# A change to a kernel

A Trainium2 kernel in raw Bass. Each change is traced through the code before it is run; then its result is given, and at the end why.

## The inputs

From the reference program:

~~~python
D_MODEL = 1024
BATCH = 1
SEQ = 1024
DEPTH = 2
DEC_BATCH = 8
DEC_SEQ = 4
PAST_LEN = 1024
PAGE_SIZE = 128
N_MIXERS = 2
EXPAND = 2
BRANCH_W = EXPAND * D_MODEL
CONV_WIDTH = 31
HEAD_DIM = 64
VAL_DIM = 2 * HEAD_DIM
N_HEADS = BRANCH_W // VAL_DIM
N_KV_HEADS = N_HEADS // 4
GROUP = N_HEADS // N_KV_HEADS
Q_W = N_HEADS * 2 * HEAD_DIM
KV_W = N_KV_HEADS * 2 * HEAD_DIM
ROT_DIM = HEAD_DIM // 4
ROPE_THETA = 500000.0
BLOCK_Q = 128
RMS_EPS = 1e-6
LN_EPS = 1e-5
SCALE = HEAD_DIM ** -0.5
N_CONV_LAYERS = (DEPTH + N_MIXERS - 1) // N_MIXERS
N_ATTN_LAYERS = DEPTH // N_MIXERS
kernel_name = 'hybrid_conformer_conv_diff_attn_step'
_drawn_inputs = setup_inputs
def setup_inputs(seed: int = 0) -> dict:
    key = jax.random.key(seed)
    ks = jax.random.split(key, 24)
    f32 = jnp.float32
    nrm = lambda k, shape, s: s * jax.random.normal(k, shape, f32)
    n_pages = PAST_LEN // PAGE_SIZE
    n_phys = (DEC_BATCH * n_pages * 5) // 4
    page_table = jax.random.permutation(ks[5], n_phys)[:DEC_BATCH * n_pages]
    page_table = page_table.reshape(DEC_BATCH, n_pages).astype(jnp.int32)
    return {
        'x_prompt': nrm(ks[0], (BATCH, SEQ, D_MODEL), 1.0),
        'x_sample': nrm(ks[1], (DEC_BATCH, DEC_SEQ, D_MODEL), 1.0),
        'state_conv': nrm(ks[2], (N_CONV_LAYERS, DEC_BATCH, CONV_WIDTH - 1, BRANCH_W), 0.5),
        'cache_k': nrm(ks[3], (N_ATTN_LAYERS, n_phys, PAGE_SIZE, N_KV_HEADS, 2 * HEAD_DIM), 1.0),
        'cache_v': nrm(ks[4], (N_ATTN_LAYERS, n_phys, PAGE_SIZE, N_KV_HEADS, VAL_DIM), 1.0),
        'page_table': page_table,
        'norm_g': 1.0 + nrm(ks[6], (DEPTH, D_MODEL), 0.02),
        'final_norm_g': 1.0 + nrm(ks[7], (D_MODEL,), 0.02),
        'conv_w_in': nrm(ks[8], (N_CONV_LAYERS, D_MODEL, 3 * BRANCH_W), D_MODEL ** -0.5),
        'conv_dw_w': nrm(ks[9], (N_CONV_LAYERS, CONV_WIDTH, BRANCH_W), CONV_WIDTH ** -0.5),
        'conv_dw_b': nrm(ks[10], (N_CONV_LAYERS, BRANCH_W), 0.01),
        'conv_ln_g': 1.0 + nrm(ks[11], (N_CONV_LAYERS, BRANCH_W), 0.02),
        'conv_ln_b': nrm(ks[12], (N_CONV_LAYERS, BRANCH_W), 0.01),
        'conv_w_out': nrm(ks[13], (N_CONV_LAYERS, BRANCH_W, D_MODEL), BRANCH_W ** -0.5),
        'attn_w_in': nrm(ks[14], (N_ATTN_LAYERS, D_MODEL, Q_W + 2 * KV_W + BRANCH_W), D_MODEL ** -0.5),
        'attn_lambda_q1': nrm(ks[15], (N_ATTN_LAYERS, HEAD_DIM), 0.1),
        'attn_lambda_k1': nrm(ks[16], (N_ATTN_LAYERS, HEAD_DIM), 0.1),
        'attn_lambda_q2': nrm(ks[17], (N_ATTN_LAYERS, HEAD_DIM), 0.1),
        'attn_lambda_k2': nrm(ks[18], (N_ATTN_LAYERS, HEAD_DIM), 0.1),
        'attn_subln_g': 1.0 + nrm(ks[19], (N_ATTN_LAYERS, VAL_DIM), 0.02),
        'attn_w_out': nrm(ks[20], (N_ATTN_LAYERS, BRANCH_W, D_MODEL), BRANCH_W ** -0.5),
    }
def setup_inputs(seed=0):
    import zlib
    import numpy as np
    out = dict(_drawn_inputs(seed))
    spreads = {}
    factors = {'final_norm_g': 2.861,
     'conv_dw_b': 6.337,
     'conv_ln_g': 5.872,
     'conv_ln_b': 8.0,
     'attn_lambda_q1': 2.691,
     'attn_lambda_k1': 3.695,
     'attn_lambda_q2': 2.873,
     'attn_lambda_k2': 5.814,
     'attn_subln_g': 8.0}
    for name, (base, spread) in spreads.items():
        noise = np.random.default_rng([zlib.crc32(name.encode()), seed]).standard_normal(out[name].shape)
        drawn = base * np.exp(spread * noise) if base else spread * noise
        out[name] = __import__('jax').numpy.asarray(drawn.astype(out[name].dtype))
    for name, factor in factors.items():
        out[name] = (out[name] * factor).astype(out[name].dtype)
    return out
~~~

## The kernel

This version passes the check below. Parts that the changes do not touch are left out, as marked.

~~~python
from contextlib import ExitStack
import math
import numpy as np
import concourse.bass as bass
from concourse import mybir
F32 = mybir.dt.float32
F32R = mybir.dt.float32r
BF16 = mybir.dt.bfloat16
I32 = mybir.dt.int32
ALU = mybir.AluOpType
ACT = mybir.ActivationFunctionType
AX = mybir.AxisListType
P = 128
D = 1024
KD = D // P
NP_TOK, NB, NT = 1024, 8, 4
NS_TOK = NB * NT
T = NP_TOK + NS_TOK
CH = T // 3
E = 2048
JT = E // P
# ... lines 22 to 24 left out
NG, GH = 4, 4
# ... lines 26 to 30 left out
QT = NP_TOK // P
# ... lines 32 to 56 left out
        self.sem, self.n, self.off = sem, 0, 0
# ... lines 58 to 69 left out
    half = ROT // 2
# ... lines 71 to 89 left out
def build(nc, a, o):
    ctx = ExitStack()
    with ctx:
        def sem(name):
            return ctx.enter_context(nc.semaphore(name))
        base = (nc.sbuf_base + 31) // 32 * 32
        cursor = [base]
        def place(name, shape, dt=F32, at=None):
            size = (int(np.prod(shape[1:])) * 4 + 31) // 32 * 32
            if at is None:
                at = cursor
            t = nc.alloc_sbuf_tensor_at(name, list(shape), dt, offset=at[0])
            at[0] += size
            return t
# ... lines 104 to 114 left out
        eps_rms, eps_ln, neglam, subg, rowcoef = (misc[:, i:i + 1] for i in range(5))
# ... lines 116 to 122 left out
        def slot(n):
            return [slots0 + n * SLOT]
        ps = nc.alloc_psum_tensor("ps", [P, 8, 512], F32)
# ... lines 126 to 141 left out
        gate_d = [scratch("gate0", [JT, P, T]), scratch("gate1", [JT, P, T])]
        q_d = scratch("q_rot", [JT, P, T])
# ... lines 144 to 161 left out
        def make_hi(act, n, s, turn, reused=True, used=None):
# ... lines 163 to 165 left out
            act.activation(whi[s][:, :, :], raw[s][:, :, :], ACT.Copy).then_inc(w_hi, 1)
        def make_lo(pool, n, s):
            pool.wait_ge(w_hi, n + 1)
            pool.tensor_tensor(wlo[s][:, :, :], raw[s][:, :, :], whi[s][:, :, :].bitcast(F32),
                               ALU.subtract).then_inc(w_lo, 1)
        def make_hi_ahead(act, n, d, turn):
            act.wait_ge(raw_in[d], turn * 16)
            act.activation(whi2[d][:, :, :], raw[d][:, :, :], ACT.Copy).then_inc(w_hi, 1)
        def make_lo_ahead(pool, n, d):
            pool.wait_ge(w_hi, n + 1)
            pool.tensor_tensor(wlo2[d][:, :, :], raw[d][:, :, :], whi2[d][:, :, :].bitcast(F32),
                               ALU.subtract).then_inc(w_lo, 1)
# ... lines 178 to 193 left out
        def column_sums(pe, src, bank, start=True, stop=True, col=0):
# ... lines 195 to 200 left out
        def spread(pe, cols9, bank, p0=P - NS_TOK):
# ... lines 202 to 235 left out
        def norm_add(pool, nm, k, first):
            pool.wait_ge(nm.sq_ready, nm.t - KD + k + 1)
            if first:
                pool.tensor_scalar(ssum[:, :], sq[:, :], 1.0, 1.0, ALU.mult, ALU.mult).then_inc(nm.sum_ready, 1)
# ... lines 240 to 258 left out
        def lo_part(engine, nm, k):
            engine.wait_ge(nm.hi_ready, nm.t + k + 1)
            engine.tensor_tensor(Hlo[:, k, :], nm.nh[k % 4][:, :], Hhi[:, k, :].bitcast(F32),
                                 ALU.subtract).then_inc(nm.lo(k)[0], 1)
        def norm_dve(dve, nm, gcol):
            for k in range(KD):
# ... lines 265 to 267 left out
                dve.scalar_tensor_tensor(out=nm.nh[k % 4][:, :], in0=Y[:, k, :], scalar=cols[:, gcol + k:gcol + k + 1],
                                         in1=spread_out(3), op0=ALU.mult, op1=ALU.mult).then_inc(nm.h_ready, 1)
# ... lines 270 to 273 left out
        def norm_act(act, nm):
            for k in range(KD):
                act.wait_ge(nm.h_ready, nm.t + k + 1)
                act.activation(Hhi[:, k, :], nm.nh[k % 4][:, :], ACT.Copy).then_inc(nm.hi_ready, 1)
# ... lines 278 to 293 left out
        at = slot(46)
# ... lines 295 to 300 left out
        at = slot(32)
# ... lines 302 to 373 left out
        def setup_act(act):
# ... lines 375 to 388 left out
            act.activation(cols[:, :], ps[:, 6, 0:N_COLS], ACT.Copy).then_inc(cols_ready, 1)
        def taps_act(act):
            act.wait_ge(dw_turned, 1)
            act.activation(dww[:, :, :], ps[:, 7, 0:JT * TAPS].rearrange("p (j k) -> p j k", j=JT),
                           ACT.Copy).then_inc(dw_ready, 1)
# ... lines 394 to 420 left out
        def lambda_dve(dve):
# ... lines 422 to 443 left out
            dve.scalar_tensor_tensor(out=rowcoef, in0=cc[:, 1:2], scalar=neglam, in1=cc[:, 0:1],
                                     op0=ALU.mult, op1=ALU.add).then_inc(dve_step.sem, dve_step.up())
# ... lines 446 to 461 left out
        at = slot(47)
# ... lines 463 to 468 left out
        at = [slot(32)[0] + 29952]
# ... lines 470 to 558 left out
        def out_proj_sp(sp, op, n0, w, res, nxt, loaded=0):
# ... lines 560 to 592 left out
        with nc.Block() as block:
            @block.sync
            def _(sp):
# ... lines 596 to 598 left out
                def spill(g):
                    sp.wait_ge(sg_done, g + 1)
                    sp.dma_start(gate_d[0][g], sg[:, :]).then_inc(sg_out, 16)
                def load_gate(j):
                    sp.wait_ge(sg_out, 16 * (j + 1))
                    sp.dma_start(sgl[j % 4][:, :], gate_d[0][j]).then_inc(sgl_in[j % 4], 16)
# ... lines 605 to 701 left out
            def _(act):
# ... lines 703 to 715 left out
                n_done = [0]
# ... lines 717 to 730 left out
                def sample_window(j):
# ... lines 732 to 735 left out
                    act.activation(win[:, :, PAD:WIN], U[j % 2][:, PAD + NP_TOK:PAD + T].rearrange(
                        "p (b t) -> p b t", b=NB), ACT.Copy).then_inc(win_ready, 1)
                    act.activation(us[j % 2][:, 526:527], U[j % 2][:, PAD + NP_TOK - 1:PAD + NP_TOK], ACT.Copy)
                    act.activation(tails[:, j, :], U[j % 2][:, NP_TOK:PAD + T], ACT.Copy).then_inc(tails_ready, 1)
# ... lines 740 to 755 left out
                def copy_a(j):
# ... lines 757 to 760 left out
                    act.activation(acc_a[:, :], acc[0], ACT.Copy).then_inc(a_copied, 1)
# ... lines 762 to 776 left out
                act.activation(lsmp[:, :], ps[:, 0, CH:CH + 2 * NS_TOK], ACT.Copy).then_inc(ln_act, 1)
# ... lines 778 to 792 left out
                def gated_hi(j):
                    act.wait_ge(p_ready, j + 1)
                    act.activation(Ghi[:, j, :], tt[j % 5][:, :], ACT.Copy).then_inc(ghi_ready, 1)
# ... lines 796 to 808 left out
            def _(pool):
# ... lines 810 to 812 left out
                n_done = [0]
# ... lines 814 to 847 left out
            def _(dve):
# ... lines 849 to 866 left out
                def gated(j):
# ... lines 868 to 872 left out
                    dve.tensor_tensor(chunks(U[j % 2][:, PAD:PAD + T]), pset(n % 2), chunks(sigb[:, :]),
                                      ALU.mult).then_inc(u_done, 1)
# ... lines 875 to 881 left out
                def tap_a(j, i):
# ... lines 883 to 888 left out
                    else:
                        dve.wait_ge(a_tap, NE * j + i)
                        dve.scalar_tensor_tensor(out=acc[0][:, 0:n], in0=uk, scalar=wk, in1=acc[0][:, 0:n],
                                                 op0=ALU.mult, op1=ALU.add).then_inc(a_tap, 1)
                def tap_b(j, i):
                    uk, wk = U[j % 2][:, 1 + 2 * i:1 + 2 * i + 2 * HALF - 1:2], dww[:, j, 2 * i + 1:2 * i + 2]
                    if i == 0:
                        dve.wait_ge(conv_out, 2 * j)
                        dve.tensor_scalar(acc[1], uk, wk, None, ALU.mult).then_inc(b_tap, 1)
                    else:
                        dve.wait_ge(b_tap, NO * j + i)
                        dve.scalar_tensor_tensor(out=acc[1], in0=uk, scalar=wk, in1=acc[1],
                                                 op0=ALU.mult, op1=ALU.add).then_inc(b_tap, 1)
# ... lines 902 to 913 left out
                def sample_products(j):
# ... lines 915 to 917 left out
                    dve.tensor_tensor(smp[:, :, :, :].rearrange("p b t k -> p (b t) k"), windows,
                                      w_j.to_broadcast([P, NS_TOK, TAPS]), ALU.mult).then_inc(samples, 1)
# ... lines 920 to 964 left out
                dve.tensor_scalar(lmean[:, :], ps[:, 6, 0:NXT], 1.0 / E, None, ALU.mult).then_inc(ln_dve, 1)
                dve.wait_ge(ln_dve, 1)
                dve.tensor_tensor(lroot[:, :], lmean[:, :], lmean[:, :], ALU.mult).then_inc(ln_dve, 1)
                dve.wait_ge(ln_dve, 2)
                dve.scalar_tensor_tensor(out=lroot[:, :], in0=ps[:, 6, 16:16 + NXT], scalar=1.0 / E, in1=lroot[:, :],
                                         op0=ALU.mult, op1=ALU.subtract).then_inc(ln_dve, 1)
# ... lines 971 to 975 left out
                dve.tensor_tensor(lmean[:, :], lmean[:, :], lroot[:, :], ALU.mult).then_inc(ln_dve, 1)
                dve.wait_ge(ln_act, ACT_SAMPLES)
                csmp = C[:, :, NP_TOK:T]
                dve.tensor_tensor(csmp, csmp, lsmp[:, 0:NS_TOK].rearrange("p (o n) -> p o n", o=1).to_broadcast(
                    [P, JT, NS_TOK]), ALU.mult).then_inc(ln_dve, 1)
                dve.wait_ge(ln_dve, DVE_SCALED)
                dve.tensor_tensor(csmp, csmp, lsmp[:, NS_TOK:2 * NS_TOK].rearrange("p (o n) -> p o n", o=1).to_broadcast(
                    [P, JT, NS_TOK]), ALU.subtract).then_inc(ln_dve, 1)
                spread_ps = ps[:, 6:8, :].rearrange("p b n -> p (b n)")
                dve.wait_ge(ln_pe, PE_RSTD)
                for j in range(JT):
                    dve.tensor_tensor(C[:, j, 0:NP_TOK], C[:, j, 0:NP_TOK], spread_ps, ALU.mult).then_inc(c_scaled, 1)
                dve.wait_ge(ln_pe, PE_SHIFT)
                def shifted(j):
                    dve.tensor_tensor(C[:, j, 0:NP_TOK], C[:, j, 0:NP_TOK], spread_ps, ALU.subtract).then_inc(z_ready, 1)
                def gate(j):
                    dve.wait_ge(silu_ready, j + 1)
                    dve.wait_ge(sgl_in[j % 4], 16 * (j // 4 + 1))
                    dve.tensor_tensor(tt[j % 5][:, :], tt[j % 5][:, :], sgl[j % 4][:, :], ALU.mult).then_inc(p_ready, 1)
# ... lines 995 to 1010 left out
        at = slot(26)
# ... lines 1012 to 1029 left out
        def spill_gate(sp, i, s):
            sp.wait_ge(sga_done, 2 * i + s + 1)
            sp.dma_start(gate_d[1][2 * i + s], sga[s][:, :]).then_inc(sga_out[s], 16)
# ... lines 1033 to 1041 left out
        def turn_rows_last(pe, v):
# ... lines 1043 to 1050 left out
            pe.transpose(ps[0:NS_TOK, 6, 0:P], qs[s][:, NP_TOK:T], ident).then_inc(rows_turned, 1)
        def rows_evac(act, v, last=False):
# ... lines 1053 to 1055 left out
            for part in range(3):
                act.wait_ge(rows_turned, 3 * (v - JT) + part + 1)
                if part < 2:
                    act.activation(rows[s][:, 4 * part:4 * part + 4, :],
                                   ps[:, 6 + part, :].rearrange("p (t e) -> p t e", t=4), ACT.Copy
                                   ).then_inc(rows_ready, 1)
                else:
                    b = 6 if last else 3 * (1 - s) + 1
                    act.activation(rows[s][0:NS_TOK, QT, :], ps[0:NS_TOK, b, 0:P], ACT.Copy
                                   ).then_inc(rows_ready, 1)
        OG = place("OG", [P, JT, T], F32, slot(16))
        kraw = place("kraw", [P, NP_TOK], F32, slot(32))
        vraw = place("vraw", [P, QT, P], F32, slot(33))
        khi = place("khi", [P, NP_TOK], F32R, slot(34))
# ... lines 1070 to 1078 stand in the diff
        p1_at, wide_at = [at[0]], slot(44)
        at = slot(0)
        aThi = [place("aThi0", [P, 4, 512], F32R, at), place("aThi1", [P, 8, 512], F32R, at)]
# ... lines 1082 to 1086 left out
        stats = place("stats", [P, GH * QT, 20], F32, at)
        p1 = [place("p1_0", [P, 5 * P], F32, p1_at), place("p1_1", [P, 6 * P], F32, wide_at),
              place("p1_2", [P, NP_TOK], F32, [raw_at[0]]), place("p1_3", [P, NP_TOK], F32, [raw_at[1]])]
        p0_at = [p1_at, wide_at, at, at, at, at, at, slot(46)]
        p0 = [place(f"p0_{i}", [P, (i + 1) * P], F32, p0_at[i]) for i in range(QT)]
# ... lines 1092 to 1116 stand in the diff
                keys = slice(512 * part, 512 * part + 512)
                act.activation(khi[:, keys], kraw[:, keys], ACT.Copy).then_inc(kvhi_ready, 1)
        def k_lo(dve, g, part):
            keys = slice(512 * part, 512 * part + 512)
            dve.wait_ge(kvhi_ready, 3 * g + part + 1)
            dve.tensor_tensor(klo[:, keys], kraw[:, keys], khi[:, keys].bitcast(F32), ALU.subtract).then_inc(k_ready, 1)
# ... lines 1123 to 1129 stand in the diff
            def _(sp):
                sp.dma_start(cos[:, :], a["c_cos"]).then_inc(consts_in, 16)
                sp.dma_start(sin[:, :], a["c_sin"]).then_inc(consts_in, 16)
                def store_q(j, s):
                    sp.wait_ge(qr_ready, j + 1)
                    sp.dma_start(q_d[j], qr[s][:, :]).then_inc(qr_out[s], 16)
# ... lines 1136 to 1145 left out
                with sp.Fori(1, JT // 2) as i:
# ... lines 1147 to 1163 left out
                def gate(i, last):
                    for s in range(2):
                        if not last:
# ... lines 1167 to 1173 left out
                with sp.Fori(1, JT // 2 - 1) as i:
                    gate(i, False)
                for s in range(2):
# ... lines 1177 to 1184 stand in the diff
                    sp.wait_ge(sga_out[s], 16 * JT // 2)
                sp.wait_ge(res_out[1], 16)
            @block.tensor
            def _(pe):
# ... lines 1189 to 1191 left out
                with pe.Fori(1, JT // 2) as i:
# ... lines 1193 to 1196 left out
                def turn_rows(v):
# ... lines 1198 to 1211 left out
                    pe.transpose(ps[0:NS_TOK, b, 0:P], src[:, NP_TOK:T], ident).then_inc(rows_turned, 1)
# ... lines 1213 to 1224 left out
                with pe.Fori(1, JT // 2) as i:
# ... lines 1226 to 1230 left out
            def _(act):
                def copy_out(u, s, turn, first=False, scale=1.0):
# ... lines 1233 to 1236 left out
                    act.activation(chunks(qs[s][:, :]), pset(s), ACT.Copy, scale=scale).then_inc(qs_ready, 1)
# ... lines 1238 to 1244 left out
                for u in range(JT, NQK):
# ... lines 1246 to 1251 left out
                    act.activation(chunks(qs[s][:, :]), pset(s), ACT.Copy).then_inc(qs_ready, 1)
# ... lines 1253 to 1270 left out
            def _(pool):
                norm_pool(pool, norms[1])
                pool.wait_ge(consts_in, 48)
                def rot(u, s, first=False):
# ... lines 1275 to 1278 left out
                    pool.tensor_tensor(qc[s][:, :], qs[s][:, :], cos[:, :], ALU.mult).then_inc(qc_ready, 1)
                rot(0, 0, True)
                rot(1, 1, True)
                with pool.Fori(1, JT // 2) as i:
# ... lines 1283 to 1286 left out
                with pool.Fori(NR // 2, (NQK + JT) // 2) as i:
# ... lines 1288 to 1291 left out
            def _(dve):
# ... lines 1293 to 1296 left out
                def rot(u, s, out_turn):
                    dve.wait_ge(swap_in[s], out_turn * 4 + 64)
                    dve.tensor_tensor(rsn[s][:, :], qw[s][:, :], sin[:, :], ALU.mult).then_inc(rs_ready, 1)
# ... lines 1300 to 1303 left out
                with dve.Fori(0, JT // 2) as i:
# ... lines 1305 to 1315 left out
        def page_number(sp, b, page):
            return sp.value_load(ptab[0:1, bass.ds(b * PAGES + page, 1)], min_val=0, max_val=n_phys - 1)
        def load_keys(sp, b, s, free=None):
            for page in range(PAGES):
# ... lines 1320 to 1322 left out
                sp.dma_start(kpage[s][:, page, :], a["cache_k"][0][bass.ds(n, 1)].rearrange(
                    "o p g e -> (o p) (g e)")).then_inc(keys_in[s], 16)
        NX = GH * QT
        LAG = 6
        UNITS = 12
# ... lines 1328 to 1334 stand in the diff
        N_NM, N_RUN, N_E, N_SA, N_ES, N_SB, N_S, N_LAM, N_T0, N_R1, N_U = 0, 4, 6, 7, 10, 11, 14, 15, 16, 17, 19
        S_STEP = 4
        def due(y, top, steps):
            return [(j, steps[y - UNITS * j]) for j in range(min(y, top - 1) // UNITS + 1) if y - UNITS * j in steps]
# ... lines 1339 to 1363 left out
            return 2 * x + wides(x)
        with nc.Block() as block:
# ... lines 1366 to 1372 stand in the diff
                        if j == 0 and not last:
                            sp.wait_ge(k_ready, 2 * g + 2)
                            load_k(sp, g + 1)
# ... lines 1376 to 1383 stand in the diff
                sp.wait_ge(lam_in, 80)
                load_keys(sp, 0, 0, free=(s_done, 2 * NU * NG))
            @block.tensor
            def _(pe):
                def scores(g, x, n):
# ... lines 1389 to 1392 left out
                    if i == 0:
                        pe.wait_ge(qlo_ready, GH * g + j + 1)
# ... lines 1395 to 1398 left out
                    for m, (ql, kr) in enumerate(((qhi, khi), (qhi, klo), (qlo, khi))):
# ... lines 1400 to 1409 left out
                def turn(g, y):
# ... lines 1411 to 1413 left out
                    if tg >= 2:
                        pe.wait_ge(lo_done, NU * g + tg - 1)
# ... lines 1416 to 1418 left out
                    mm.then_inc(tg_done, 1)
                def values(g, j, half, blocks):
                    nb = 4 + 4 * half
                    if blocks[0] == 0:
                        if half == 0:
                            pe.wait_ge(v_ready, g + j // GH + 1)
                        pe.wait_ge(lo_done, NU * g + UNITS * j + (4 if half == 0 else UNITS - 1))
                        if j >= 1:
                            pe.wait_ge(ssq_done, 2 * (GH * g + j - 1) + half + 1)
                    if half == 1 and blocks[0] == 4:
                        pe.wait_ge(lo_done, NU * g + UNITS * j + UNITS)
# ... lines 1430 to 1433 left out
                                           start=b == 0 and n == 0, stop=b == nb - 1 and n == 2)
                    if blocks[-1] == nb - 1:
# ... lines 1436 to 1441 stand in the diff
                    mm.then_inc(n_done, 1)
                def step(g, y, top):
                    late = y % NU == 0
                    if y < top and not late:
                        scores(g, *tile_of(y))
                    if 0 <= y - LAG < top:
                        turn(g, y - LAG)
                    for h, part in due(y, top, VALUES):
                        values(g, h, *part)
                    if y < top and late:
                        scores(g, *tile_of(y))
                    for h, half in due(y, top, TOTALS):
# ... lines 1454 to 1457 left out
                with pe.Fori(0, NG - 1) as g:
                    for y in range(PRE, NU + PRE):
                        step(g, y, 2 * NU)
                for y in range(PRE, NU + TAIL):
                    step(NG - 1, y, NU)
# ... lines 1463 to 1472 stand in the diff
                    act.wait_ge(s_done, 2 * NU * g - 2 * (1 - part))
                    act.activation(khi[:, keys], kraw[:, keys], ACT.Copy).then_inc(kvhi_ready, 1)
                def v_hi(g):
                    act.wait_ge(vraw_in, 16 * (g + 1))
                    act.wait_ge(pv_done, 2 * GH * g)
                    act.activation(vhi[:, :, :], vraw[:, :, :], ACT.Copy).then_inc(kvhi_ready, 1)
                def exp(g, x, n, c):
                    if n == 0:
                        act.wait_ge(mx_done, 2 * NU * g + 2 * unit_of(x, n) + c + 1)
                    else:
                        act.wait_ge(run_done, 4 * GH * g + wides(x) + 1)
                    if n == 0 and c == 0 and x >= QT:
                        act.wait_ge(tg_done, NU * g + tgroups(x - QT)[-1][0] + 1)
# ... lines 1486 to 1496 left out
                def hi(g, y):
# ... lines 1498 to 1501 left out
                    if j >= 1 and i % 4 == 0 and n == 0:
                        act.wait_ge(pv_done, 2 * (GH * g + j - 1) + half + 1)
                    act.wait_ge(tg_done, NU * g + tg + 1)
                    act.activation(aThi[half][:, b0:b0 + nb, (i % 4) * P:(i % 4 + 1) * P],
                                   ps[:, 4 + tg % 2, 0:nb * P].rearrange("p (b n) -> p b n", b=nb),
                                   ACT.Copy).then_inc(hi_done, 1)
# ... lines 1508 to 1515 stand in the diff
                    act.activation(ssq[:, bass.ds(QT * (GH * g + j) + 4 * half, 4)], ps[:, 6 + half, 0:4], ACT.Copy
                                   ).then_inc(ssq_done, 1)
                def step(g, y, top):
                    j = y // UNITS
                    if y in (NU - 1, NU) and top > NU:
                        k_hi(g + 1, y - NU + 1)
                    if 0 <= y - LAG < top:
                        hi(g, y - LAG)
                    if y < top:
# ... lines 1525 to 1529 left out
                    if y % NU == NEW_VALUES and y < top:
                        v_hi(g + y // NU)
                    if y % UNITS == NEXT_Q and UNITS * (j + 1) < top:
                        q_hi(g, j + 1)
                    for h, half in due(y, top, OUTPUTS):
                        output(g, h, half)
                    for h, half in due(y, top, SUMS):
                        sums(g, h, half)
                act.activation(identb[:, :], ident, ACT.Copy).then_inc(consts_r, 1)
                act.activation(causalb[:, :], causal, ACT.Copy).then_inc(consts_r, 1)
                for y in range(PRE):
                    step(0, y, NU)
                with act.Fori(0, NG - 1) as g:
# ... lines 1543 to 1547 left out
            def _(dve):
# ... lines 1549 to 1563 left out
                def coefficients(g, x):
# ... lines 1565 to 1567 left out
                    if wide:
                        dve.wait_ge(weight_done, 8 * GH * g + 2 * wides(x) + 2)
                        step_up(dve.tensor_reduce(stat(x, N_ES, 2, 2), stat_pairs(x, N_E), AX.X, ALU.mult))
# ... lines 1571 to 1573 left out
                    dve.tensor_reduce(stat(x, N_T0), stat(x, N_S, 2), AX.X, ALU.mult).then_inc(rc_done, 1)
                    dve.reciprocal(stat(x, N_R1), stat(x, N_S + S_STEP)).then_inc(rc_done, 1)
                    if wide:
                        dve.wait_ge(rc_done, 20 * GH * g + coefs(x) + 1)
                        dve.tensor_reduce(stat(x, N_U), stat(x, N_E + 2, 2, N_T0 - N_E - 2), AX.X, ALU.mult
                                          ).then_inc(rc_done, 1)
                    if i == QT - 1:
                        s0 = stats[:, QT * (j % GH):QT * (j % GH) + QT, N_S]
                        dve.tensor_tensor(sumsq[:, bass.ds(QT * (GH * g + j), QT)], s0, s0, ALU.mult)
                def lo(g, y):
# ... lines 1584 to 1587 left out
                    dve.wait_ge(hi_done, NU * g + tg + 1)
                    cs = slice((i % 4) * P, (i % 4 + 1) * P)
                    dve.tensor_tensor(aTlo[half][:, b0:b0 + nb, cs],
# ... lines 1591 to 1596 stand in the diff
                    if y < top:
                        maxes(g, *tile_of(y))
                    if y == NU and top > NU:
                        k_lo(dve, g + 1, 1)
                    if 0 <= y - 1 < top and is_last(y - 1):
# ... lines 1602 to 1607 stand in the diff
                    dve_step.enter(g, 0, 2 * 4 * GH)
                    for y in range(PRE, NU + PRE):
# ... lines 1610 to 1614 left out
            def _(pool):
                def v_lo(g):
                    pool.wait_ge(kvhi_ready, 3 * g + 3)
                    pool.tensor_tensor(vlo[:, :, :], vraw[:, :, :], vhi[:, :, :].bitcast(F32), ALU.subtract
                                       ).then_inc(v_ready, 1)
                def join(g, x):
                    w, last = P * (x % QT + 1), 512 * (parts(x) - 1)
                    a, b = p0[x % QT], p1[x % 4]
                    pool.wait_ge(rc_done, 20 * GH * g + coefs(x + 1))
                    pool.sem_inc(p1_begun, 1)
                    if last:
                        pool.tensor_scalar(b[:, 0:512], b[:, 0:512], stat(x, N_U), stat(x, N_R1),
                                           ALU.mult, ALU.mult).then_inc(pn_done, 1)
                        pool.tensor_scalar(a[:, 0:512], a[:, 0:512], stat(x, N_E), 1.0,
                                           ALU.mult, ALU.mult).then_inc(pn_done, 1)
                    pool.tensor_scalar(b[:, last:w], b[:, last:w], stat(x, N_T0), stat(x, N_R1),
                                       ALU.mult, ALU.mult).then_inc(pn_done, 1)
                    pool.wait_ge(pn_done, 16 * GH * g + x + 1 + 2 * wides(x + 1))
                    pool.tensor_tensor(a[:, 0:w], a[:, 0:w], b[:, 0:w], ALU.add).then_inc(comb_done, 1)
                def step(g, y, top):
                    j = y // UNITS
                    if y < top and is_last(y):
                        join(g, tile_of(y)[0])
                    if y % UNITS == NEXT_Q and UNITS * (j + 1) < top:
                        q_lo(pool, g, j + 1)
                    if y % NU == NEW_VALUES and y < top:
# ... lines 1641 to 1643 left out
                with pool.Fori(0, NG - 1) as g:
# ... lines 1645 to 1648 left out
        at = slot(0)
        kpage.append(place("kpage1", [P, PAGES, NG * VD], F32, at))
        vpage = [place(f"vpage{s}", [P, PAGES, NG * VD], F32, at) for s in range(2)]
        od = place("o_dec", [2 * NG * GH * NT, NG * VD], F32, at)
        sel = place("sel_dec", [P, NG * GH * NT], F32, at)
# ... lines 1654 to 1658 left out
        at = slot(32)
        kT = [place(f"kT{g}", [P, PAST], F32, at if g < 2 else [raw_at[g - 2]]) for g in range(NG)]
        pd = place("p_dec", [P, PAST + NT], F32, at)
        aTd = place("aT_dec", [P, PAGES, NG * GH * NT], F32, at)
        aTn = place("aT_new", [NT, NG * GH * NT], F32, at)
        qsT = place("q_samples", [P, JT, NS_TOK], F32, at)
        knew = place("k_new", [P, NG, NS_TOK], F32, at)
        vnew = [place(f"v_new{s}", [NT, NG * VD], F32, at) for s in range(2)]
        Qz = place("Qz", [P, NG, P], F32, at)
# ... lines 1668 to 1679 stand in the diff
        values_in = [sem("values_in0"), sem("values_in1")]
        qz_zero, qz_ready, kt_turned, kev_act, kev_dve, ds_done = (sem(x) for x in (
# ... lines 1682 to 1687 left out
        with nc.Block() as block:
            @block.sync
            def _(sp):
                def load_values(b, s, free=None):
                    for page in range(PAGES):
                        n = page_number(sp, b, page)
                        if page == 0 and free is not None:
                            sp.wait_ge(*free)
                        sp.dma_start(vpage[s][:, page, :], a["cache_v"][0][bass.ds(n, 1)].rearrange(
# ... lines 1697 to 1709 stand in the diff
                with sp.Fori(0, NB // 2 - 1) as i:
# ... lines 1711 to 1723 stand in the diff
                    for half in range(2):
                        f = 2 * g + half
# ... lines 1726 to 1732 left out
                def score(b):
# ... lines 1734 to 1739 left out
                    for g in range(NG):
                        mm = pe.matmul(ps[:, 2, 0:NT], Qz[:, g, :], knew[:, g, bass.ds(NT * b, NT)],
# ... lines 1742 to 1751 left out
                def scores(b, s, i, before=None, last=None):
                    pe.wait_ge(keys_in[s], 16 * PAGES * (i + 1))
                    for g in range(NG):
# ... lines 1755 to 1757 left out
                        if g == JOIN_AFTER and before is not None:
                            if last is not None:
                                choose(last)
                            pe.wait_ge(og_scaled, 4 * b + 1)
# ... lines 1762 to 1771 left out
                def spread_root(b, part):
                    pe.wait_ge(rcol_ready, b + 1)
                    pe.wait_ge(og_scaled, 4 * b + part)
# ... lines 1775 to 1811 left out
                pe.wait_ge(og_scaled, 4 * NB)
# ... lines 1813 to 1818 left out
            def _(act):
                def keys_out(b, g):
                    act.wait_ge(kt_turned, 2 * NG * b + 2 * g + 1)
                    act.wait_ge(ds_done, b)
                    act.activation(kT[g][:, 0:512], ps[:, 3 + (2 * g) % 3, :], ACT.Copy).then_inc(kev_act, 1)
# ... lines 1824 to 1833 left out
                def values_out(b):
                    act.wait_ge(dpv_done, b + 1)
                    act.activation(od[:, :], ps[:, 7, :], ACT.Copy).then_inc(od_ready, 1)
                def chosen_out(b):
                    act.wait_ge(sel_done, b + 1)
                    act.activation(OG[:, :, bass.ds(NP_TOK + NT * b, NT)],
                                   ps[:, 7, 0:64].rearrange("p (h t) -> p h t", t=NT), ACT.Copy).then_inc(do_ready, 1)
# ... lines 1841 to 1850 left out
                def roots(b):
                    act.wait_ge(spread_ready, 4 * b)
                    act.activation(rcol[:, :], ssq[:, bass.ds(2 * QT * b, 2 * QT)], ACT.Copy).then_inc(rcol_ready, 1)
# ... lines 1854 to 1875 left out
                with act.Fori(1, NB - 1) as b:
                    sequence(b, last=b - 1)
# ... lines 1878 to 1882 left out
                act.activation(dsq[:, :].rearrange("p (h n) -> p h n", h=JT), OG[:, :, NP_TOK:T], ACT.Square
# ... lines 1884 to 1887 left out
            def _(dve):
                dve.memset(Qz[:, :, :], 0.0).then_inc(qz_zero, 1)
                dve.scalar_tensor_tensor(out=ssq[:, :], in0=sumsq[:, :], scalar=RMS_EPS * VD, in1=ssq[:, :],
                                         op0=ALU.mult, op1=ALU.add).then_inc(root_step, 1)
# ... lines 1892 to 1910 left out
                def divide(b):
# ... lines 1912 to 1917 left out
                    dve.tensor_tensor(st6[:, 7:8], st6[:, 6:7], rowcoef, ALU.mult
                                      ).then_inc(dve_step.sem, dve_step.up())
                    dve.wait_ge(dve_step.sem, dve_step.now())
                    dve.tensor_scalar(zc[:, :], rowsel, st6[:, 7:8], None, ALU.mult).then_inc(zc_ready, 1)
# ... lines 1922 to 1924 left out
                    dve.tensor_copy(aTn[:, :], ps[0:NT, 7, 64:128]).then_inc(at_ready, 1)
                def scale(b, part):
# ... lines 1927 to 1934 stand in the diff
                        if g == 0:
                            scale(b, 0)
# ... lines 1937 to 1944 left out
                with dve.Fori(0, NB - 1) as b:
# ... lines 1946 to 1949 left out
                og = OG[:, :, NP_TOK:T]
# ... lines 1951 to 1954 left out
                dve.scalar_tensor_tensor(out=og, in0=og, scalar=subg, in1=d3, op0=ALU.mult, op1=ALU.mult
                                         ).then_inc(smp_step, 1)
                dve.wait_ge(smp_step, 5)
# ... lines 1958 to 1970 stand in the diff
        ohi_ready, y_turned, yo_act, yo_pool, yo_dve, gfin_in, y_out = (sem(x) for x in (
            "ohi_ready", "y_turned", "yo_act", "yo_pool", "yo_dve", "gfin_in", "y_out"))
        def y_banks(t):
            return 2 * ((t + 1) % 4)
        def o_lo(engine, j, done):
            engine.wait_ge(ohi_ready, j + 1)
            og, hi = (x[:, bass.ds(j, 1), :].rearrange("p o n -> p (o n)") for x in (OG, Ghi))
            engine.tensor_tensor(Glo[:, bass.ds(j, 1), :].rearrange("p o n -> p (o n)"), og, hi.bitcast(F32),
                                 ALU.subtract).then_inc(done, 1)
        with nc.Block() as block:
# ... lines 1981 to 2014 left out
            def _(act):
                for half in range(2):
                    with act.Fori(KD * half, KD * half + KD) as j:
                        act.activation(Ghi[:, bass.ds(j, 1), :].rearrange("p o n -> p (o n)"),
                                       OG[:, bass.ds(j, 1), :].rearrange("p o n -> p (o n)"), ACT.Copy
# ... lines 2020 to 2031 left out
            def _(dve):
# ... lines 2033 to 2040 left out
                for t in range(NXT):
                    dve.wait_ge(y_turned, t + 1)
                    dve.scalar_tensor_tensor(out=yo[t][:, 0:512], in0=ps[:, y_banks(t), :], scalar=ncol[:, t:t + 1],
                                             in1=gfin[:, 0:512], op0=ALU.mult, op1=ALU.mult).then_inc(yo_dve, 1)
# ... lines 2045 to 2076 left out
~~~

## The check

Each version is built for the chip and then run in the instruction-level simulator with its race detector on. The run must end, and the outputs must be finite and agree with the reference within bounds. A version can fail by a data race, a semaphore race, a deadlock, NaN or inf, wrong values, a read of memory that it has not written, or a refusal by the build. The simulator fills memory that was never written with NaN and refuses most reads of bytes that still belong to an earlier tile.

## Change 1, to the kernel above

~~~diff
--- before.py
+++ after.py
@@ -1070,9 +1070,10 @@
         klo = place("klo", [P, NP_TOK], F32R, slot(35))
         vhi = place("vhi", [P, QT, P], F32R, slot(36))
         vlo = place("vlo", [P, QT, P], F32R, slot(37))
-        qraw = [place(f"qraw{s}", [P, NP_TOK], F32, slot(38 + s)) for s in range(2)]
+        qraw = place("qraw", [P, NP_TOK], F32, slot(38))
+        gate = place("gate_head", [P, NP_TOK], F32, slot(43))
         qhi = [place(f"qhi{s}", [P, NP_TOK], F32R, slot(40 + s)) for s in range(2)]
-        qlo = [place(f"qlo{s}", [P, NP_TOK], F32R, slot(42 + s)) for s in range(2)]
+        qlo = [place(f"qlo{s}", [P, NP_TOK], F32R, slot(39 + 3 * s)) for s in range(2)]
         at = slot(45)
         ssq = place("ssq", [P, JT * QT], F32, at)
         sumsq = place("exp_sums_sq", [P, JT * QT], F32, at)
@@ -1092,25 +1093,27 @@
         assert at[0] <= slot(16)[0] and slot(46)[0] + 4 * NP_TOK <= 229344
         assert p1_at[0] <= slot(46)[0] and wide_at[0] <= slot(45)[0]
         kraw_in, vraw_in = sem("kraw_in"), sem("vraw_in")
-        qraw_in = [sem("qraw_in0"), sem("qraw_in1")]
+        qraw_in, gate_in = sem("qraw_in"), sem("gate_in")
         consts_r, kvhi_ready, k_ready, v_ready, qhi_ready, qlo_ready = (sem(x) for x in (
             "consts_r", "kvhi_ready", "k_ready", "v_ready", "qhi_ready", "qlo_ready"))
         s_done, mx_done, exp_done, rc_done, pn_done, comb_done = (sem(x) for x in (
             "scores_done", "max_done", "exp_done", "coef_ready", "p1_scaled", "a_ready"))
-        tg_done, hi_done, lo_done, pv_done, oev, n_done, ssq_done, og_done = (sem(x) for x in (
-            "turn_group", "aT_hi", "aT_lo", "pv_done", "o_copied", "osq_total", "ssq_copied", "og_done"))
+        tg_done, hi_done, lo_done, pv_done, oev, n_done, ssq_done, og_gated = (sem(x) for x in (
+            "turn_group", "aT_hi", "aT_lo", "pv_done", "o_copied", "osq_total", "ssq_copied", "og_gated"))
         p1_begun = sem("p1_begun")
         run_done, weight_done = sem("run_max_done"), sem("weight_done")
-        def load_q(sp, h, s):
-            sp.dma_start(qraw[s][:, :], q_d[h][:, 0:NP_TOK]).then_inc(qraw_in[s], 16)
+        def load_q(sp, h):
+            sp.dma_start(qraw[:, :], q_d[h][:, 0:NP_TOK]).then_inc(qraw_in, 16)
+        def load_gate_of(sp, h):
+            sp.dma_start(gate[:, :], gate_d[1][h][:, 0:NP_TOK]).then_inc(gate_in, 16)
         def load_k(sp, g):
             sp.dma_start(kraw[:, :], k_d[g][:, 0:NP_TOK]).then_inc(kraw_in, 16)
         def load_v(sp, g):
             v = o["v_rows_prompt"][0, 0].rearrange("(n p) g e -> p n (g e)", p=P)
             sp.dma_start(vraw[:, :, :], v[:, :, bass.ds(g * VD, VD)]).then_inc(vraw_in, 16)
         def q_hi_first(act):
-            act.wait_ge(qraw_in[0], 16)
-            act.activation(qhi[0][:, :], qraw[0][:, :], ACT.Copy).then_inc(qhi_ready, 1)
+            act.wait_ge(qraw_in, 16)
+            act.activation(qhi[0][:, :], qraw[:, :], ACT.Copy).then_inc(qhi_ready, 1)
         def k_hi_first(act):
             act.wait_ge(kraw_in, 16)
             for part in range(2):
@@ -1123,7 +1126,7 @@
         def q_lo(pool, g, j):
             s = j % 2
             pool.wait_ge(qhi_ready, GH * g + j + 1)
-            pool.tensor_tensor(qlo[s][:, :], qraw[s][:, :], qhi[s][:, :].bitcast(F32), ALU.subtract
+            pool.tensor_tensor(qlo[s][:, :], qraw[:, :], qhi[s][:, :].bitcast(F32), ALU.subtract
                                ).then_inc(qlo_ready, 1)
         with nc.Block() as block:
             @block.sync
@@ -1177,8 +1180,7 @@
                     sp.wait_ge(qr_out[s], 16 * NR // 2)
                     sp.wait_ge(rows_out[s], 32 * NG)
                 load_k(sp, 0)
-                load_q(sp, 0, 0)
-                load_q(sp, 1, 1)
+                load_q(sp, 0)
                 load_v(sp, 0)
                 gate(JT // 2 - 1, True)
                 for s in range(2):
@@ -1328,7 +1330,7 @@
         NU = UNITS * GH
         VALUES = {13: (0, (0,)), 14: (0, (1, 2)), 15: (0, (3,)),
                   18: (1, (0, 1)), 19: (1, (2, 3)), 20: (1, (4, 5)), 21: (1, (6, 7))}
-        OUTPUTS, TOTALS, SUMS = {16: 0, 22: 1}, {19: 0, 25: 1}, {20: 0, 26: 1}
+        OUTPUTS, GATED, TOTALS, SUMS = {16: 0, 22: 1}, {17: 0, 23: 1}, {19: 0, 25: 1}, {20: 0, 26: 1}
         NEW_VALUES, NEXT_Q = 10, 1
         PRE = max(SUMS) - UNITS + 1
         TAIL = PRE
@@ -1366,7 +1368,10 @@
             @block.sync
             def _(sp):
                 sp.wait_ge(qlo_ready, 1)
-                load_q(sp, 2, 0)
+                load_q(sp, 1)
+                load_gate_of(sp, 0)
+                sp.wait_ge(qlo_ready, 2)
+                load_q(sp, 2)
                 def body(g, last=False):
                     for j in range(GH):
                         h = GH * g + j
@@ -1376,8 +1381,11 @@
                             sp.wait_ge(v_ready, g + 1)
                             load_v(sp, g + 1)
                         if j + 3 < GH or not last:
-                            sp.wait_ge(qlo_ready, h + 2)
-                            load_q(sp, h + 3, (j + 3) % 2)
+                            sp.wait_ge(qlo_ready, h + 3)
+                            load_q(sp, h + 3)
+                        if j + 1 < GH or not last:
+                            sp.wait_ge(og_gated, 2 * h + 2)
+                            load_gate_of(sp, h + 1)
                 with sp.Fori(0, NG - 1) as g:
                     body(g)
                 body(NG - 1, last=True)
@@ -1436,6 +1444,7 @@
                         mm.then_inc(pv_done, 1)
                 def total(g, j, half):
                     pe.wait_ge(oev, 2 * (GH * g + j) + half + 1)
+                    pe.wait_ge(og_gated, 2 * (GH * g + j) + half + 1)
                     for q in range(4):
                         mm = pe.matmul(ps[:, 6 + half, q:q + 1], osq[:, q * P:(q + 1) * P], ones[:, 0:1],
                                        start=True, stop=True)
@@ -1463,10 +1472,10 @@
             @block.scalar
             def _(act):
                 def q_hi(g, j):
-                    act.wait_ge(qraw_in[j % 2], 16 * (2 * g + j // 2 + 1))
+                    act.wait_ge(qraw_in, 16 * (GH * g + j + 1))
                     if j >= 2:
                         act.wait_ge(s_done, 2 * NU * g + 2 * UNITS * (j - 1))
-                    act.activation(qhi[j % 2][:, :], qraw[j % 2][:, :], ACT.Copy).then_inc(qhi_ready, 1)
+                    act.activation(qhi[j % 2][:, :], qraw[:, :], ACT.Copy).then_inc(qhi_ready, 1)
                 def k_hi(g, part):
                     keys = slice(512 * part, 512 * part + 512)
                     act.wait_ge(kraw_in, 16 * (g + 1))
@@ -1508,8 +1517,6 @@
                 def output(g, j, half):
                     act.wait_ge(pv_done, 2 * (GH * g + j) + half + 1)
                     act.wait_ge(n_done, 2 * (GH * g + j) + half)
-                    act.activation(OG[:, bass.ds(GH * g + j, 1), 512 * half:512 * half + 512].rearrange(
-                        "p o n -> p (o n)"), ps[:, 6 + half, :], ACT.Copy)
                     act.activation(osq[:, :], ps[:, 6 + half, :], ACT.Square).then_inc(oev, 1)
                 def sums(g, j, half):
                     act.wait_ge(n_done, 2 * (GH * g + j) + half + 1)
@@ -1591,6 +1598,15 @@
                                       ps[:, 4 + tg % 2, 0:nb * P].rearrange("p (b n) -> p b n", b=nb),
                                       aThi[half][:, b0:b0 + nb, cs].bitcast(F32), ALU.subtract
                                       ).then_inc(lo_done, 1)
+                def gated_out(g, j, half):
+                    h = GH * g + j
+                    dve.wait_ge(oev, 2 * h + half + 1)
+                    if half == 0:
+                        dve.wait_ge(gate_in, 16 * (h + 1))
+                    dve.scalar_tensor_tensor(
+                        out=OG[:, bass.ds(h, 1), 512 * half:512 * half + 512].rearrange("p o n -> p (o n)"),
+                        in0=gate[:, 512 * half:512 * half + 512], scalar=subg, in1=ps[:, 6 + half, :],
+                        op0=ALU.mult, op1=ALU.mult).then_inc(og_gated, 1)
                 def step(g, y, top):
                     if y == NU - 1 and top > NU:
                         k_lo(dve, g + 1, 0)
@@ -1602,6 +1618,8 @@
                         coefficients(g, tile_of(y - 1)[0])
                     if 0 <= y - LAG < top:
                         lo(g, y - LAG)
+                    for h, half in due(y, top, GATED):
+                        gated_out(g, h, half)
                 for y in range(PRE):
                     step(0, y, NU)
                 with dve.Fori(0, NG - 1) as g:
@@ -1668,12 +1686,10 @@
         zc = place("zc", [P, NG * GH * NT], F32, at)
         assert at[0] <= slot(38)[0]
         at = slot(42)
-        sgh = [place(f"sgh{s}", [P, NP_TOK], F32, at) for s in range(2)]
         sgs = place("sg_samples", [P, JT, NS_TOK], F32, at)
         dsq = place("dsq", [P, JT * NS_TOK], F32, at)
         assert at[0] <= slot(45)[0]
         qk_in, og_scaled = sem("qk_in"), sem("og_scaled")
-        sgh_in = [sem("sgh_in0"), sem("sgh_in1")]
         spread_ready, rcol_ready = sem("spread_ready"), sem("rcol_ready")
         od_ready, sel_done = sem("od_ready"), sem("sel_done")
         root_step = sem("root_step")
@@ -1697,13 +1713,9 @@
                             "o p g e -> (o p) (g e)")).then_inc(values_in[s], 16)
                     sp.dma_start(vnew[s][:, :], o["v_rows_sample"][0][bass.ds(b, 1)].rearrange(
                         "o t g e -> (o t) (g e)")).then_inc(values_in[s], 16)
-                def load_gates(h, s):
-                    sp.dma_start(sgh[s][:, :], gate_d[1][h][:, 0:NP_TOK]).then_inc(sgh_in[s], 16)
                 sp.dma_start(qsT[:, :, :], q_d.rearrange("j p n -> p j n")[:, :, NP_TOK:T]).then_inc(qk_in, 16)
                 sp.dma_start(knew[:, :, :], k_d.rearrange("g p n -> p g n")[:, :, NP_TOK:T]).then_inc(qk_in, 16)
                 sp.dma_start(sgs[:, :, :], gate_d[1].rearrange("j p n -> p j n")[:, :, NP_TOK:T]).then_inc(qk_in, 16)
-                for s in range(2):
-                    load_gates(s, s)
                 load_keys(sp, 1, 1)
                 load_values(0, 0)
                 load_values(1, 1)
@@ -1711,13 +1723,7 @@
                     for s in range(2):
                         b = 2 * i + s
                         load_keys(sp, b + 2, s, free=(kt_turned, 2 * NG * (b + 1)))
-                        for t in range(2):
-                            sp.wait_ge(og_done, 2 * b + t + 1)
-                            load_gates(2 * b + 2 + t, t)
                         load_values(b + 2, s, free=(dpv_done, b + 1))
-                for t in range(2):
-                    sp.wait_ge(og_done, JT - 4 + t + 1)
-                    load_gates(JT - 2 + t, t)
             @block.tensor
             def _(pe):
                 def turn_pages(b, s, g):
@@ -1927,8 +1933,7 @@
                     h, c0 = 2 * b + part // 2, 512 * (part % 2)
                     og = OG[:, bass.ds(h, 1), c0:c0 + 512].rearrange("p o n -> p (o n)")
                     dve.wait_ge(spread_ready, 4 * b + part + 1)
-                    dve.scalar_tensor_tensor(out=og, in0=og, scalar=subg, in1=ps[:, 6, :], op0=ALU.mult,
-                                             op1=ALU.mult).then_inc(og_scaled, 1)
+                    dve.tensor_tensor(og, og, ps[:, 6, :], ALU.mult).then_inc(og_scaled, 1)
                 def sequence(b, before=None):
                     for g in range(NG):
                         keys_out(b, g)
@@ -1958,13 +1963,6 @@
                 dve.tensor_tensor(og, og, sgs[:, :, :], ALU.mult).then_inc(smp_step, 1)
             @block.gpsimd
             def _(pool):
-                with pool.Fori(0, JT // 2) as i:
-                    for s in range(2):
-                        h = 2 * i + s
-                        og = OG[:, bass.ds(h, 1), 0:NP_TOK].rearrange("p o n -> p (o n)")
-                        pool.wait_ge(og_scaled, 2 * h + 2)
-                        pool.wait_ge(sgh_in[s], 16 * (i + 1))
-                        pool.tensor_tensor(og, og, sgh[s][:, :], ALU.mult).then_inc(og_done, 1)
                 pool.wait_ge(smp_step, 6)
         yo = [place(f"yo{t}", [P, D], F32, slot(t)) for t in range(NXT)]
         gfin = place("g_final", [P, D], F32, slot(46))
~~~

### Trace

1. The diff, hunk by hunk.
- Buffers: one `qraw` (slot 38) replaces two; `gate` goes at slot 43; `qlo` moves from slots 42/43 to 39/42.
- Semaphores and helpers: `qraw_in` becomes a single semaphore, `gate_in` is new, `og_gated` replaces `og_done`. `load_q` loses its slot, `load_gate_of` is added, and `q_hi_first` and `q_lo` read the single `qraw`.
- Projection block: `load_q(sp, 1, 1)` goes.
- Schedule: `GATED = {17: 0, 23: 1}` is added.
- Attention SP: loads of q 1, gate 0 and q 2 come first; `body` waits `qlo_ready` at h+3, and waits `og_gated` before the next gate load.
- PE `total` gains an `og_gated` wait.
- ACT: `q_hi` has a new count; `output` loses its copy to `OG`.
- DVE: `gated_out` reads `ps[:, 6 + half, :]`, `gate` and `subg`, and writes `OG`.
- Decode: `sgh`, its loads and the Pool gating loop go; `scale` becomes a two-operand multiply on bank 6.

2. Slots 38 to 43. `NP_TOK` floats are 4096 bytes, one slot per tile as before. The map is qraw 38, qlo0 39, qhi 40 and 41, qlo1 42, gate 43; `wide_at` starts at 44. Nothing printed overlaps, and no region grows.

3. Is slot 39 free when Pool first writes `qlo[0]`? In the projection block the old code loaded `qraw1` into slot 39 after SP's waits on `qr_out` and `rows_out`, so the slot was free at that point. Now `load_q(sp, 0)` follows the same waits, `q_hi_first` waits `qraw_in` 16, and `q_lo` waits `qhi_ready` 1. The Pool write therefore comes after those waits by a chain of semaphores.

4. Single `qraw`, first trips. Load 0 gives `qraw_in` 16, then `qhi_ready` 1 and `qlo_ready` 1. SP waits `qlo_ready` 1 and loads q 1. `q_lo` itself waited on the ACT copy, so both readers have finished. At y=1 `q_hi(0,1)` waits 32. SP waits `qlo_ready` 2 and loads q 2. At y=13 `q_hi(0,2)` waits 48. Only one load is in flight, so the shared count is exact; this matters because the Trainium skill's page on DMA warns about two DMAs in flight on one semaphore.

5. Middle and last trips. Head h in `body` waits `qlo_ready` h+3 and loads q h+3. For h=4 that is 7, reached at y=61 counted from group 0, and q 7 is needed at y=73. The last load is h=12, q 15, waiting 15. The final group's condition `j + 3 < GH` stops there. Sixteen loads meet sixteen `q_hi` calls, and `16 * (GH * g + j + 1)` agrees.

6. Can SP's in-order waits form a cycle? After q h+3, SP waits `og_gated` 2h+2, produced by DVE at y=12h+23. The next q load may start after y=12(h+2)+1 = 12h+25 and is used at y=12h+37. At j=0 of a later group, `v_ready` comes at 48g+10 and the preceding gate wait at 48g+11; the v load is needed at 48g+58 and the k load near 48g+47. Gate h+1 is needed at 12h+29, after its release at 12h+23. Every wait points to an earlier step.

7. `GATED` through `due`. `PRE` is 26-12+1 = 15, so the prologue y=0..14 has no entry. A loop trip y=15..62 meets 17, 23, 29, 35, 41, 47, 53, 59: eight calls, two per head. In the final pass top is 48, and `min(y, 47) // 12` still admits j=3. Total 32. `total` waits up to 2·15+1+1 = 32, consistent.

8. Does the new wait close a cycle among PE, DVE and ACT? DVE at y=17 waits `oev` 1 from ACT's `output` at y=16, which waits `pv_done` from PE at y=15 (`VALUES[15]` is block 3, the last of half 0). PE needs `og_gated` 1 only at y=19. PE's half-1 values at y=20 need `lo_done` 12, and DVE's twelfth `lo` (index 11) is issued at y=17, before `gated_out` in the same step. ACT at y=22 needs `n_done` 2h+1 from PE at y=19, which depends on DVE 17 and ACT 16. The order always descends.

9. PSUM banks 6 and 7. Three engines use one bank: ACT Square, then DVE, then PE totals into columns 0 to 3. The Trainium skill's PSUM page says colliding engines on one bank and quadrant raise an error, with no arbitration. Here DVE waits `oev`, PE's `total` waits `og_gated`, ACT's `sums` waits `n_done`, and the next head's `values` waits `ssq_done`. All accesses are chained. The same chain keeps DVE from reading columns overwritten by totals.

10. `gate` contents. Half 0 waits `gate_in` 16(h+1); half 1 follows on the same DVE queue, after that wait has passed. The overwrite waits `og_gated` 2h+2, so both halves have been read. `gate_d[1]` is complete: SP waits `sga_out[s]` for all stores in the projection block.

11. Operands. `gated_out` has `gate` in SBUF, `subg` as a [P,1] scalar, and one PSUM tensor: within the one-PSUM-input rule. The output is fp32 SBUF. `scale`'s new form also has one PSUM input.

12. Is `subg` ready a block earlier? Its writer is left out. `rowcoef` beside it is built in `lambda_dve`, among the setup functions, but where that function is called and where `subg` is written is not printed. This stays unresolved; nothing printed places its write late.

13. Names. The conv DVE `def gate(j)` and projection SP `def gate(i, last)` are local to their functions, so they do not rebind the outer `gate` used by `load_gate_of` and `gated_out`. Uses of `og_done` or `sgh` in unprinted lines cannot be checked; each printed one is removed.

14. `load_keys(sp, 0, 0, free=(s_done, 2 * NU * NG))` runs in the attention block. The placement of `kpage[0]` is not printed, though decode leaves slots 38 to 41 unused between its asserts. If it is there, it now covers `qlo[0]`, whose last reader is a score matmul counted by `s_done`; `qraw`'s readers precede those scores. Slot 43, still read by late `gated_out` calls, lies outside that range.

15. Decode. Old product: o·subg·root, then gate. New: gate·subg·o, then root. `osq` still squares ungated PSUM values, so the root is unchanged. Samples keep `scalar=subg` and `sgs`. The removed Pool waits served only the removed gating and the `sgh` reload; `OG` is consumed in the following block, after DVE's `scale` calls in this one.

16. Forecast: a pass. The riskiest new access is DVE's read of banks 6/7 between Square and the totals; `dve.wait_ge(oev, 2 * h + half + 1)` and `pe.wait_ge(og_gated, 2 * (GH * g + j) + half + 1)` close it. The remaining doubt is the unprinted writer of `subg` and the unprinted placements.

Verdict before the run: it passes the check (chance of passing: 86 in 100).

### Result

The version passed the check. It also gave the right result on a Trainium2 chip.

## Why change 1 passed

A near version failed with a data race:

~~~text
PsumBankConflict: PSUM bank conflict (core 0): Activation READ(ps) and the earlier DVE READ(ps) both use PSUM bank 7, partitions 0-31, and nothing orders them: the earlier instruction is DVE instruction #1982 and engine Activation is only synchronized with DVE instructions through #1981.
[cut]
~~~

From that version to this one:

~~~diff
--- before.py
+++ after.py
@@ -1601,5 +1601,5 @@
                 def gated_out(g, j, half):
                     h = GH * g + j
-                    dve.wait_ge(pv_done, 2 * h + half + 1)
+                    dve.wait_ge(oev, 2 * h + half + 1)
                     if half == 0:
                         dve.wait_ge(gate_in, 16 * (h + 1))
~~~

The likeliest break was the new DVE read of `ps[:, 6 + half, :]` in `gated_out`, because ACT squares that same bank. `dve.wait_ge(oev, 2 * h + half + 1)` keeps them apart: `oev` is raised by `act.activation(osq[:, :], ps[:, 6 + half, :], ACT.Square).then_inc(oev, 1)`, so DVE starts reading only after that Square completes. Behind DVE, `pe.wait_ge(og_gated, ...)` in `total` delays PE's writes to columns 0 to 3, and `sums` waits `n_done`.

The near version waited `pv_done` there. ACT's `output` waits the same `pv_done` count, so finished values released both readers, and in the last head's half 1 nothing ordered them. In every other call the `lo` just before `gated_out` waits `hi_done` from an ACT `hi` issued after that Square; at y=59 of the final pass `y - LAG` is past `top`, so there is no `lo`. Its message names an Activation read and a DVE read of bank 7, which is half 1; the Activation read is likely the Square, since the read in `sums` comes after `og_gated` and `n_done`. ACT's `n_done` wait in half 1 covers only half 0's `gated_out` (y=53), after which that pass gives DVE nothing but half 1's `gated_out`; this fits the missing last DVE instruction.

The deciding rule is that two engines may not use one bank and quadrant together, two reads included. The message shows it, and the Trainium skill's PSUM page says the same of the chip. The near version on a chip: not run.

The trace in hindsight. The forecast was right. Step 9 decided it: "DVE waits `oev`". One clause in it is false: "the next head's `values` waits `ssq_done`". That wait sits under `if j >= 1`, so half 1 at j=0 (y=18) of groups 1 to 3 has none. There bank 7 is held by `total` of the previous head (y=61 of the trip before), which waited `og_gated`, and by `lo_done`, which needs an ACT `hi` issued after `sums`. The passing kernel has that same guard.

The recounts in steps 5 to 8 (16 q loads, 32 gated calls, `lo_done` 12 at y=20) stand. Steps 12, 13 and 14 rested on left-out lines; the pass settles the doubts about `subg`, other uses of removed names and `kpage[0]` for this run.

To carry over. When work on a PSUM bank is split so that a second engine also reads it, check that the new reader waits on the first reader's completion, since a shared wait on the producer leaves the two reads unordered in one bank.
